# A change to a kernel

A Trainium2 kernel in raw Bass. Each change is traced through the code before it is run; then its result is given, and at the end why.

## The inputs

From the reference program:

~~~python
D_MODEL = 1024
BATCH = 1
SEQ = 512
DEPTH = 2
DEC_BATCH = 8
DEC_SEQ = 1
PAST_LEN = 1024
PAGE_SIZE = 128
N_HEADS = 16
HEAD_DIM = 64
KV_HEADS_A = 4
KV_HEADS_B = 2
G_A = N_HEADS // KV_HEADS_A
G_B = N_HEADS // KV_HEADS_B
IDX_HEADS = 8
IDX_DIM = 64
TOPK_MAX = 256
WINDOW = 128
Q_BLOCK = 128
N_BUCKETS = 32
MAX_DISTANCE = 128
D_FF = 4 * D_MODEL
ALPHA = (2 * DEPTH) ** 0.25
BETA = (8 * DEPTH) ** -0.25
N_A_LAYERS = (DEPTH + 1) // 2
N_B_LAYERS = DEPTH // 2
LN_EPS = 1e-5
NEG = -1e30
ATTN_SCALE = HEAD_DIM ** -0.5
IDX_SCALE = IDX_HEADS ** -0.5 * IDX_DIM ** -0.5
A_SIZES = [N_HEADS * HEAD_DIM, KV_HEADS_A * HEAD_DIM, KV_HEADS_A * HEAD_DIM, IDX_HEADS * IDX_DIM, IDX_DIM, IDX_HEADS]
A_IN = sum(A_SIZES)
A_SPLIT_POINTS = [int(c) for c in np.cumsum(A_SIZES)[:-1]]
B_SIZES = [N_HEADS * HEAD_DIM, KV_HEADS_B * HEAD_DIM, KV_HEADS_B * HEAD_DIM]
B_IN = sum(B_SIZES)
B_SPLIT_POINTS = [int(c) for c in np.cumsum(B_SIZES)[:-1]]
~~~

The reference program's inputs, by name, type and shape:

~~~text
x_prompt: float32 [1, 512, 1024]
x_sample: float32 [8, 1, 1024]
cache_k: float32 [1, 80, 128, 4, 64]
cache_v: float32 [1, 80, 128, 4, 64]
cache_idx_k: float32 [1, 80, 128, 64]
state_win_k: float32 [1, 8, 128, 2, 64]
state_win_v: float32 [1, 8, 128, 2, 64]
page_table: int32 [8, 8]
rel_bias_table: float32 [32, 16]
a_w_in: float32 [1, 1024, 2120]
a_w_out: float32 [1, 1024, 1024]
a_idx_ln_g: float32 [1, 64]
a_idx_ln_b: float32 [1, 64]
b_w_in: float32 [1, 1024, 1280]
b_w_out: float32 [1, 1024, 1024]
b_sink: float32 [1, 16]
ln1_g: float32 [2, 1024]
ln1_b: float32 [2, 1024]
ln2_g: float32 [2, 1024]
ln2_b: float32 [2, 1024]
mlp_w1: float32 [2, 1024, 4096]
mlp_w2: float32 [2, 4096, 1024]
~~~

## The kernel

This version passes the check below. Parts that the changes do not touch are left out, as marked.

~~~python
from contextlib import ExitStack
import math
import numpy as np
import concourse.bass as bass
from concourse import mybir
F32 = mybir.dt.float32
F32R = mybir.dt.float32r
I32 = mybir.dt.int32
ALU = mybir.AluOpType
ACT = mybir.ActivationFunctionType
AXX = mybir.AxisListType.X
P = 128
D = 1024
KT = D // P
# ... lines 15 to 33 left out
A_IN, A_OUT, MLP0, B_IN, B_OUT, MLP1, U_END = 0, 14, 22, 86, 96, 104, 168
CHUNKS = 4
SKEW = 768
POOL_LO = (8, 16)
LO_SKIP = POOL_LO[1] - POOL_LO[0]
# ... lines 39 to 56 left out
A11, A12, S4, A22, S3, S1, S2 = range(7)
BANK = {A12: 0, S4: 1, A22: 2, S3: 3, S1: 4, S2: 5, A11: 6}
HOME = (4, 0, 5, 1, 6, 2, 7, 3)
class Sevens:
# ... lines 61 to 66 left out
    def products(self, p, block):
        order = (S4, A11, S3, S1, S2) if p == 0 else (A11, S4, S3, S1, S2)
        return 5 * self.pair(p) + order.index(block) + 1
    def splits(self, p, block):
        return 4 * self.pair(p) + {A11: 1, S4: 2, S3: 3, S1: 4, S2: 4}[block]
# ... lines 72 to 150 left out
def program(nc, io):
    with ExitStack() as ctx:
# ... lines 153 to 195 left out
        WHI = place("WHI", [P, 2, KT, P], F32R)
        WLO = place("WLO", [P, 2, KT, P], F32R)
# ... lines 198 to 201 left out
        WRAW = place("WRAW", [P, 3, KT, P], at=words[0])
# ... lines 203 to 271 left out
        slot_hi = (WHI[:, 0], WHI[:, 1], WQ[:, 0], WK[:, 0],
                   WBT[:, 0:KT, 0:P], WBT[:, 0:KT, P:2 * P])
        slot_lo = (WLO[:, 0], WLO[:, 1], WQ[:, 1], WK[:, 1],
# ... lines 275 to 287 left out
        raw_in = [sem("raw_in0"), sem("raw_in1")]
# ... lines 289 to 300 left out
        hi_done = sem("hi_done")
        lo_pool, lo_dve = sem("lo_pool"), sem("lo_dve")
# ... lines 303 to 340 left out
        blk_hi, blk_lo, s_sum, prod = sem("blk_hi"), sem("blk_lo"), sem("s_sum"), sem("prod")
# ... lines 342 to 344 left out
        def wait_product(eng, sv, p, block):
            if block in (A12, A22):
# ... lines 347 to 384 left out
        def load_values(eng, q, numbers):
            eng.wait_ge(unit_done, A_OUT)
# ... lines 387 to 400 left out
        def _(sp):
            def load_unit(u, slot):
                sp.dma_start(WRAW[:, slot, :, :].rearrange("p k m -> p (k m)"),
# ... lines 404 to 432 left out
            with sp.Fori(1, POOL_LO[0] // 2) as i:
                for s in range(2):
                    early(i, s)
            early(POOL_LO[0] // 2, 0)
# ... lines 437 to 442 left out
            early(POOL_LO[0] // 2, 1)
# ... lines 444 to 449 left out
            for u in range(POOL_LO[0] + 2, POOL_LO[1]):
                sp.wait_ge(lo_pool, u - 1 - POOL_LO[0])
                load_unit(u, u % 2)
                some = late[2 * (u - POOL_LO[0] - 2):][:2]
# ... lines 454 to 460 left out
            sp.wait_ge(lo_pool, LO_SKIP)
            for s in range(2):
                load_unit(POOL_LO[1] + s, s)
# ... lines 464 to 472 left out
            with sp.Fori(POOL_LO[1] // 2 + 1, B_IN // 2 + 4) as i:
# ... lines 474 to 494 left out
                for q in range(4):
                    sp.wait_ge(x_odd, 24 + 4 * g + q + 1)
                    k, c = slice(2 * q, 2 * q + 2), slice(TG * g, TG * g + TG)
                    sp.dma_start(io["yT"][:, k, c], X32[:, k, c]).then_inc(outs, 16)
            sp.wait_ge(outs, 16 * (9 + 8))
        @block.gpsimd
        def _(pool):
            nc.gpsimd.memset(NAT[:, 4, :], 0.0).then_inc(z_nat, 1)
            nc.gpsimd.memset(QB[:], 0.0).then_inc(z_qb, 1)
            pool.wait_ge(pt_in, 16)
            for half in range(2):
                for c in range(4 - half * IDX_SP):
                    for pg in range(NPG):
                        load_index_page(pool, half, c, pg, idx_in)
            def low_part(u, slot):
                pool.wait_ge(hi_done, u + 1)
                nc.gpsimd.tensor_tensor(WLO[:, slot], WRAW[:, slot], WHI[:, slot].bitcast(F32),
                                        ALU.subtract).then_inc(lo_pool, 1)
            for n in (6, 7):
                for pg in range(NPG):
                    load_page(pool, n, pg)
            numbers = page_numbers(pool, 1, V_HALF + V_LATE)
            pool.wait_ge(ds_mm, 3)
            nc.gpsimd.memset(QB[:], 0.0).then_inc(z_qb, 1)
            for pg in range(4):
                load_page(pool, 3, pg)
            for u in range(POOL_LO[0], A_OUT):
                low_part(u, u % 2)
                if u < POOL_LO[0] + 4:
# ... lines 524 to 531 stand in the diff
                                        CST[:, C_WIN:C_WIN + 2 * P], ALU.add
                                        ).then_inc(bwin, 1)
        @block.tensor
        def _(pe):
            def unit(u, slot, hi, lo, waits=None, apart=False):
                w_hi, w_lo = (RNH, RNL) if apart else (WHI, WLO)
                for k in range(KT):
                    if waits and k in waits:
                        waits[k]()
                    for w, parts in ((w_hi, (hi, lo)), (w_lo, (hi,))):
                        tile = w[:, S1 + k // 4, k % 4, :] if apart else w[:, slot, k, :]
                        for x in parts:
                            for g in range(2):
                                mm = pe.matmul(PS[:, 2 * slot + g, 0:TG], tile,
                                               x[:, k, TG * g:TG * g + TG],
                                               start=(k == 0 and w is w_hi and x is hi),
                                               stop=(k == KT - 1 and w is w_lo))
                    if u == A_OUT - 1 and k == KT // 2 - 1:
                        mm.then_inc(x_used, 1)
                mm.then_inc(unit_done, 1)
            def wait_kv(n):
                pl = KV_PLACE[n]
                by_sp, by_pool, by_act = kv_wait(n)
                if by_sp:
                    pe.wait_ge(kv_sp[pl], by_sp)
                if by_pool:
                    pe.wait_ge(kv_pool[pl], by_pool)
                if by_act:
                    pe.wait_ge(kv_act[pl], by_act)
            def wait_lo(u):
                if u < POOL_LO[0]:
                    pe.wait_ge(lo_dve, u + 1)
                elif u < POOL_LO[1]:
                    pe.wait_ge(lo_pool, u + 1 - POOL_LO[0])
# ... lines 566 to 576 left out
            def first_mean(n, ev):
                pe.wait_ge(ev_dve, ev + 1)
# ... lines 579 to 582 left out
            def stats(n, g, ev):
                pe.wait_ge(sqs_done, 9 * n + (6, 9)[g])
                if g == 0:
                    pe.wait_ge(q_ev, 4 * n + 4)
                else:
                    pe.wait_ge(ev_dve, ev + 8)
                c = slice(TG * g, TG * g + TG)
                pe.matmul(PS[:, 4 * g, 0:TG], ones, YS[:, c], start=True, stop=False)
                pe.matmul(PS[:, 4 * g + 1, 0:TG], ones, SQS[:, c], start=True, stop=False)
                pe.matmul(PS[:, 4 * g, 0:TG], ones, YA[:, KT - 1, c], start=False, stop=True)
                pe.wait_ge(sq_done, 12 * n + (8, 12)[g])
                pe.matmul(PS[:, 4 * g + 1, 0:TG], ones, SQQ[:, 1, :], start=False, stop=True
                          ).then_inc(stat_mm, 1)
            def last_units(n, b, hi, lo, ev, waits=None, first=None):
                if first:
                    first()
                for j in range(1 if first else 0, 4):
                    wait_lo(b + j)
                    if ev + j > 1:
                        pe.wait_ge(ev_dve, ev + j - 1)
                    unit(None, j % 2, hi, lo,
                         waits if j == 0 else {2: lambda: first_mean(n, ev)} if j == 1 else None)
                for j in range(4):
                    wait_lo(b + 4 + j)
                    pe.wait_ge(ev_dve, ev + 3 + j // 2)
                    for k in range(KT):
                        part(j, LAST_SLOTS[j], k, 0, hi, lo, half_done)
                for j in range(4):
                    for k in range(KT):
                        if j == 0 and k == 6:
                            stats(n, 0, ev)
                        part(4 + j, LAST_SLOTS[j], k, 1, hi, lo, unit_done)
            def first_quad(n, u, ev):
                def x_there(g, q):
                    pe.wait_ge(x_lo, 8 * n + 4 * g + q + 2)
                def lower_half(q, js):
                    for j in js:
                        if q == 0:
                            wait_lo(u + j)
                        for k in (2 * q, 2 * q + 1):
                            part(j, FIRST_SLOTS[j], k, 0, XH, XL)
                x_there(0, 0)
# ... lines 625 to 633 stand in the diff
                for js, qs in ((range(4), (0, 1)), (range(2), (2, 3)), (range(2, 4), (2, 3))):
                    for q in qs:
                        x_there(1, q)
                        for j in js:
                            for k in (2 * q, 2 * q + 1):
                                part(4 + j, FIRST_SLOTS[j], k, 1, XH, XL, unit_done)
            def mlp(n, base, ev_base):
                hbase = 0 if base == MLP0 else 32
                def two(j, apart=False):
                    for s in range(2):
                        pe.wait_ge(lo_dve, j + (s + base + 1 - LO_SKIP))
                        pe.wait_ge(ev_dve, j + (s + ev_base - 1))
                        unit(None, s, XH, XL, apart=apart and s == 1)
                def first_half(c, i0):
                    if c < SEVEN:
                        if i0 < 3:
                            with pe.Fori(i0, 3) as i:
                                two(c * 16 + i * 2)
                        two(c * 16 + 6, apart=True)
                    else:
                        with pe.Fori(i0, 4) as i:
                            two(c * 16 + i * 2)
                def hidden_there(c):
                    waits = {k: (lambda k=k: pe.wait_ge(hl_done, c * 8 + (hbase + k + 1)))
                             for k in (5, 6, 7)}
                    waits[0] = lambda: pe.wait_ge(hl_done, c * 8 + (hbase + 5))
                    return waits
                layer = hbase // 32
                def sevens(c):
                    sv = Sevens(base, layer, c)
                    ev = ev_base + 16 * c
                    lower, upper = slice(0, TG), slice(TG, TOK)
                    operand = {A11: (HH[:, 0:4, lower], HL[:, 0:4, lower]),
                               S1: (HH[:, 0:4, upper], HL[:, 0:4, upper]),
                               A12: (HH[:, 4:8, lower], HL[:, 4:8, lower]),
                               S4: (HH[:, 4:8, upper], HL[:, 4:8, upper]),
                               S3: (HHX[:, 0], HLX[:, 0]), S2: (HHX[:, 1], HLX[:, 1]),
                               A22: (HHX[:, 2], HLX[:, 2])}
                    def weights_there(p, block):
                        if block in (A12, A22):
# ... lines 674 to 676 left out
                    def bank_there(p, block):
                        q = sv.pair(p)
                        if block in (A12, S4):
                            pe.wait_ge(ev_dve, ev + 7 + 2 * p)
                        elif block in (A22, S3):
                            pe.wait_ge(ev_dve, ev + 8 + 2 * p)
                        elif block == A11 and p == 0:
                            pe.wait_ge(ev_dve, ev + 7)
# ... lines 685 to 688 left out
                    def hidden_block(p, block, k):
# ... lines 690 to 693 left out
                        elif block in (A12, S4):
# ... lines 695 to 697 left out
                    def product(p, block, ks):
# ... lines 699 to 709 left out
                        if ks[-1] == 3:
                            mm.then_inc(unit_done if block in (A12, A22) else prod, 1)
                    whole, three, last = (0, 1, 2, 3), (0, 1, 2), (3,)
                    product(0, A11, three)
                    product(0, A12, whole)
                    product(0, S4, whole)
# ... lines 716 to 738 left out
            def prompt_attention(tn, ktile, vtile, between=None, masked=False, ahead=None):
                n0 = tn.n0
                def logits(i):
# ... lines 742 to 744 left out
                    if tn.by_pair:
                        pe.wait_ge(ev_act, A_OUT + 4 + p)
# ... lines 747 to 958 left out
            last_units(0, A_OUT, XH, XL, 0)
# ... lines 960 to 965 left out
            def input_tiles(j):
# ... lines 967 to 973 left out
                if k0 == 0:
                    wait_lo(B_IN + l)
                    pe.wait_ge(ev_act, A_OUT + l if l > 4 else A_OUT + 2)
                for k in range(k0, k0 + 4):
                    for w, parts in ((WHI, (XH, XL)), (WLO, (XH,))):
                        for x in parts:
                            for g in range(2):
                                mm = pe.matmul(PS[:, g, 0:TG], w[:, l % 2, k, :],
                                               x[:, k, TG * g:TG * g + TG],
                                               start=(k == 0 and w is WHI and x is XH),
                                               stop=(k == KT - 1 and w is WLO))
# ... lines 985 to 1026 left out
            stats(3, 1, 136)
        @block.scalar
        def _(act):
            def high_part(u, slot, static=True):
# ... lines 1031 to 1034 left out
                nc.scalar.activation(WHI[:, slot], WRAW[:, slot], ACT.Copy).then_inc(hi_done, 1)
            def banks(slot):
                return PS[:, 2 * slot:2 * slot + 2, 0:TG]
            def mlp(n, base, ev_base, nxt):
# ... lines 1039 to 1042 left out
                def rectify(c, m, amid=None, after_high=None):
# ... lines 1044 to 1052 left out
                    if amid:
                        amid()
# ... lines 1055 to 1058 left out
                def hidden_sevens(c, j, amid=None, late=None, after_high=None):
                    g, m = SEVEN * layer + c, HOME[j]
                    rectify(c, j, amid, after_high)
# ... lines 1062 to 1078 left out
                def last_of_eight(u):
                    act.wait_ge(raw_in[u % 2], 16 * (u // 2 + 1))
                    nc.scalar.activation(RNH[:, S1:S2 + 1].rearrange("p s k m -> p (s k) m"),
                                         WRAW[:, u % 2], ACT.Copy).then_inc(hi_done, 1)
# ... lines 1083 to 1085 left out
                def block_high(sv, p, block):
                    q, at = sv.pair(p), sv.slot(p, block)
                    if p and block != A11:
                        wait_product(act, sv, p - 1, {A12: A22, S1: S2}.get(block, block))
                    elif p > 1:
                        wait_product(act, sv, p - 2, A11)
                    if block == A11:
                        raw_there(sv, p, A11)
                        nc.scalar.activation(RNH[:, at], WRAW[:, 0, 0:4], ACT.Copy
                                             ).then_inc(blk_hi, 1)
                    elif block == A12:
                        raw_there(sv, p, A12)
                        raw_there(sv, p, A22)
                        nc.scalar.activation(RNH[:, A12:A22 + 1:A22 - A12], WRAW[:, 0:2, 4:8],
                                             ACT.Copy).then_inc(hi_done, 2)
                    elif block == S1:
                        act.wait_ge(s_sum, 3 * q + 2)
                        nc.scalar.activation(RNH[:, S1:S2 + 1], SRAW[:], ACT.Copy
                                             ).then_inc(blk_hi, 1)
                    else:
                        act.wait_ge(s_sum, 3 * q + (1 if block == S3 else 3))
                        nc.scalar.activation(RNH[:, at],
                                             WRAW[:, 2, 0:4] if block == S3 else WRAW[:, 2, 4:8],
                                             ACT.Copy).then_inc(blk_hi, 1)
# ... lines 1110 to 1120 left out
                                             ).then_inc(hh_done, 1)
                    def high_odd(m):
                        act.wait_ge(t_one, pair + HOME[m] + 1)
                        nc.scalar.activation(HH[:, HOME[m], :].rearrange("p (g t) -> p g t", g=2),
                                             HRAW[:, 0:2, :], ACT.Copy).then_inc(hh_done, 1)
                    def high_extra(m):
                        act.wait_ge(t_raw, pair + HOME[m] + 1)
                        nc.scalar.activation(HHX[:, :, HOME[m], :], TRAW[:], ACT.Copy
                                             ).then_inc(ht_done, 1)
                    relu(0)
                    start_sums(0, 0)
                    relu(1)
                    high_even(0)
                    start_sums(0, 2)
                    high_odd(1)
                    start_sums(0, 4)
                    relu(2)
                    start_sums(0, 6)
                    relu(3)
                    start_sums(1, 0, 2)
                    high_even(2)
                    start_sums(1, 4, 6)
                    high_extra(1)
                    high_odd(3)
                    return lambda: high_extra(3)
                for c in range(SEVEN):
                    sv = Sevens(base, layer, c)
                    amid, late = {}, {}
# ... lines 1149 to 1158 stand in the diff
                                      after_high if j == 4 else None)
                    for p in range(1, 4):
                        for block in (A11, A12, S4, S3, S1):
                            block_high(sv, p, block)
                    next_unit(base + 16 * c + 16)
                    next_unit(base + 16 * c + 17)
                for m in range(8):
                    hidden(SEVEN, m)
                    if m == 0 and layer == 0:
                        act.dma_start(BT[:, :, 256:512], bskew[:, :, 127 + 256:127 + 512]
                                      ).then_inc(bt_back, 16)
                act.wait_ge(comb, 7 * layer + 7)
                last_units(n + 1, base + 56, ev_base + 56, nxt)
            def last_units(n, b, ev, nxt):
                last = nxt == U_END
                def high(u, slot):
                    act.wait_ge(raw_in[u % 2], 16 * (u // 2 + 1))
                    nc.scalar.activation(slot_hi[slot], WRAW[:, u % 2], ACT.Copy
                                         ).then_inc(hi_done, 1)
                def square(out, src):
                    nc.scalar.activation(out, src, ACT.Square).then_inc(sq_done, 1)
                def square_half(g, j):
                    if g == 0:
                        act.wait_ge(q_ev, 4 * n + j + 1)
                        if j >= 2:
                            act.wait_ge(sqs_done, 9 * n + 2 + j)
                    else:
                        act.wait_ge(ev_dve, ev + 5 + j)
                        if j >= 2:
                            act.wait_ge(sqs_done, 9 * n + 5 + j)
                    square(SQQ[:, j % 2, :], YA[:, 4 + j, TG * g:TG * g + TG])
# ... lines 1190 to 1232 left out
                square(SQS[:], YA[:, 0, :])
                act.wait_ge(ev_dve, ev + 2)
                square(SQA[:], YA[:, 1, :])
                high(b + 5, 3)
                act.wait_ge(unit_done, b + 3)
                high(b + 6, 0)
                act.wait_ge(ev_dve, ev + 3)
                square(SQB[:], YA[:, 2, :])
                act.wait_ge(unit_done, b + 4)
                high(b + 7, 1)
                act.wait_ge(ev_dve, ev + 4)
                act.wait_ge(sqs_done, 9 * n + 1)
                square(SQA[:], YA[:, 3, :])
                if not last:
                    high(nxt, 4)
                square_half(0, 0)
                if not last:
                    high(nxt + 1, 5)
                for j in range(1, 4):
                    square_half(0, j)
                delta_square(0)
                root(0)
                if not last:
                    act.wait_ge(unit_done, b + 5)
                    high(nxt + 2, 2)
                odd(0, 0)
                x_high(0, 0)
                odd(0, 1)
# ... lines 1261 to 1271 stand in the diff
                odd(0, 3)
                x_high(0, 3)
                root(1)
                if not last:
                    act.wait_ge(unit_done, b + 8)
                    high(nxt + 4, 0)
                    high(nxt + 5, 1)
                for q in range(4):
                    odd(1, q)
                    x_high(1, q)
            def prompt_attention(tn, sink, between=None, evict=None, split=None):
                n0 = tn.n0
                def exps(i):
                    t, p, pairs, lo, hi = tn.steps[i]
                    act.wait_ge(smx, n0 + i + 1)
                    for j, (e, g, at) in enumerate(tn.heads_at(i)):
                        x = tn.pb[i % 3][:, at:at + (hi - lo) * P]
                        ins = nc.scalar.activation(x, x, ACT.Exp, bias=NMX[:, i % 3, j:j + 1],
                                                   accum_out=SM[:, i % 3, j:j + 1])
                    if sink:
                        x = SKE[:, i % 3, 0:2 * pairs]
                        ins = nc.scalar.activation(x, x, ACT.Exp)
                    ins.then_inc(pexp, 1)
                def turned(i):
                    t, p, pairs, lo, hi = tn.steps[i]
                    w = pairs * (hi - lo) * P
                    act.wait_ge(pt_mm, n0 + i + 1)
                    if i >= 2:
# ... lines 1300 to 1360 left out
            for u in range(STATIC_UNITS):
# ... lines 1362 to 1379 left out
                if u == A_OUT - 1:
                    load_first_values(act, 2, numbers)
                act.wait_ge(unit_done, u + 1)
                if u + 2 < A_OUT:
# ... lines 1384 to 1431 left out
            def sample_a(i):
# ... lines 1433 to 1439 left out
                if i in (14, 15):
                    high_part(A_OUT + i - 14, i - 14)
# ... lines 1442 to 1455 left out
            last_units(0, A_OUT, 0, MLP0)
# ... lines 1457 to 1498 left out
        def _(dve):
# ... lines 1500 to 1505 left out
            def low_part(u, slot):
                if isinstance(u, int):
                    dve.wait_ge(hi_done, u + 1)
                V.tensor_tensor(WLO[:, slot], WRAW[:, slot], WHI[:, slot].bitcast(F32),
                                ALU.subtract).then_inc(lo_dve, 1)
            def banks(slot):
                return PS[:, 2 * slot:2 * slot + 2, 0:TG]
            def mlp(n, base, ev_base, nxt):
# ... lines 1514 to 1523 left out
                def hidden_low(c, j, src):
                    m = j if c == SEVEN else HOME[j]
                    dve.wait_ge(hh_done, sq0 + 8 * c + j + 1)
                    V.tensor_tensor(HL[:, m, :].rearrange("p (g t) -> p g t", g=2), src,
                                    HH[:, m, :].bitcast(F32).rearrange("p (g t) -> p g t", g=2),
                                    ALU.subtract).then_inc(hl_done, 1)
                def next_low(c, m):
                    if m < 5 and not (c == 0 and m < 4) or c == SEVEN:
                        low_part(base + 16 * c + m + 2, m % 2)
                s32 = S32[:].rearrange("p (g t) -> p g t", g=2)
                def hidden_sevens(c, j, amid=None):
                    g, m = SEVEN * layer + c, HOME[j]
                    done = ev_base + 16 * c + j + 1
                    if m >= 4:
# ... lines 1538 to 1540 left out
                        if amid:
                            amid()
# ... lines 1543 to 1552 left out
                    if amid:
                        amid()
                    extra_low(c, m)
                def odd_difference():
                    V.tensor_tensor(HRAW[:, 1, :], HRAW[:, 2, :], HRAW[:, 0, :], ALU.subtract
                                    ).then_inc(t_one, 1)
                def odd_sums():
                    after(V.tensor_tensor(TRAW[:, 0, :], HRAW[:, 2, :], S32[:, halves[1]],
                                          ALU.subtract))
                    after(V.tensor_tensor(TRAW[:, 1, :], HRAW[:, 0, :], TRAW[:, 0, :],
                                          ALU.subtract))
                    V.tensor_tensor(TRAW[:, 2, :], S32[:, halves[0]], TRAW[:, 1, :],
                                    ALU.subtract).then_inc(t_raw, 1)
                def extra_low(c, m):
# ... lines 1567 to 1570 left out
                    V.tensor_tensor(HLX[:, :, m, :], TRAW[:], HHX[:, :, m, :].bitcast(F32),
                                    ALU.subtract).then_inc(tl_done, 1)
# ... lines 1573 to 1601 left out
                def weight_sum(sv, p, block):
                    q = sv.pair(p)
                    a12, a22 = WRAW[:, 0, 4:8], WRAW[:, 1, 4:8]
                    if block == S3:
                        u = sv.unit(p, A22)
                        dve.wait_ge(raw_in[u % 2], 16 * (u // 2 + 1))
                        dve.wait_ge(raw_in[(u - 1) % 2], 16 * ((u - 1) // 2 + 1))
                        if q:
                            dve.wait_ge(blk_lo, 4 * q)
                        V.tensor_tensor(WRAW[:, 2, 0:4], WRAW[:, 1, 0:4], WRAW[:, 0, 0:4],
                                        ALU.subtract).then_inc(s_sum, 1)
                    elif block == S1:
                        dve.wait_ge(s_sum, 3 * q + 1)
                        V.tensor_tensor(SRAW[:].rearrange("p s k m -> p s (k m)"),
                                        WRAW[:, 1:3, 0:4].rearrange("p s k m -> p s (k m)"),
                                        a22.rearrange("p (o k) m -> p o (k m)", o=1).broadcast_to(
                                            [P, 2, 4 * P]), ALU.add).then_inc(s_sum, 1)
                    else:
                        dve.wait_ge(s_sum, 3 * q + 2)
                        V.tensor_tensor(WRAW[:, 2, 4:8], a12, SRAW[:, 1], ALU.subtract
                                        ).then_inc(s_sum, 1)
                def block_low(sv, p, block):
                    at = sv.slot(p, block)
                    if block == A12:
                        both = slice(A12, A22 + 1, A22 - A12)
                        dve.wait_ge(hi_done, sv.unit(p, A22) + 1)
                        V.tensor_tensor(RNL[:, both], WRAW[:, 0:2, 4:8], RNH[:, both].bitcast(F32),
                                        ALU.subtract).then_inc(lo_dve, 2)
                        return
                    dve.wait_ge(blk_hi, sv.splits(p, block))
                    if block == S1:
                        at, src = slice(S1, S2 + 1), SRAW[:]
                    else:
                        src = {A11: WRAW[:, 0, 0:4], S4: WRAW[:, 2, 4:8], S3: WRAW[:, 2, 0:4]}[block]
                    V.tensor_tensor(RNL[:, at], src, RNH[:, at].bitcast(F32), ALU.subtract
                                    ).then_inc(blk_lo, 1)
                def take(sv, p, block):
                    last = {A12: S4, A22: S3, S1: S2}.get(block, block)
                    wait_product(dve, sv, p, block)
                    wait_product(dve, sv, p, last)
                    src = PS[:, BANK[block]:BANK[last] + 1, 0:TG]
                    if block in (A12, A22):
                        to = YA[:, 2 * p + (block == A22), :].rearrange("p (g t) -> p g t", g=2)
                    else:
                        to = SUM1[:, p:p + 1, :] if block == A11 else SUM56[:, p]
                    if sv.c == 0 and block in (A11, S1):
                        ins = V.tensor_copy(to, src)
                    else:
                        ins = V.tensor_tensor(to, to, src, ALU.add)
                    ins.then_inc(ev_dve if block in (A12, A22) else acc, 1)
                for c in range(SEVEN):
                    sv = Sevens(base, layer, c)
                    def last_of_eight():
                        u = base + 16 * c + 7
                        dve.wait_ge(hi_done, u + 1)
                        both = slice(S1, S2 + 1)
                        V.tensor_tensor(RNL[:, both].rearrange("p s k m -> p (s k) m"),
                                        WRAW[:, u % 2],
                                        RNH[:, both].bitcast(F32).rearrange(
# ... lines 1661 to 1666 stand in the diff
                    for j in range(4 if c == 0 else 0, 8):
                        next_low(c, j)
                        if c == 0 and j == 5:
                            extra_low(0, 1)
                            after(V.tensor_tensor(YA[:, 1::2, halves[0]], YA[:, 1::2, halves[0]],
                                                  YA[:, 1::2, halves[1]], ALU.subtract))
                        if j == 6:
# ... lines 1674 to 1681 stand in the diff
                    for p in range(4):
                        more = p < 3
                        first = base + 16 * c + 16
                        if p == 0:
                            block_low(sv, 1, A11)
                            weight_sum(sv, 1, S3)
                            take(sv, 0, A12)
                            weight_sum(sv, 1, S1)
                            take(sv, 0, A11)
                            weight_sum(sv, 1, S4)
                        else:
                            take(sv, p, A11)
                            if more:
                                block_low(sv, p + 1, A11)
                                weight_sum(sv, p + 1, S3)
                                weight_sum(sv, p + 1, S1)
                            else:
                                low_part(first, 0)
                            take(sv, p, A12)
                            if more:
                                weight_sum(sv, p + 1, S4)
                            else:
                                low_part(first + 1, 1)
                        if more:
                            block_low(sv, p + 1, A12)
                        take(sv, p, A22)
                        if more:
                            block_low(sv, p + 1, S4)
                            block_low(sv, p + 1, S3)
                        take(sv, p, S1)
                        if more:
                            block_low(sv, p + 1, S1)
# ... lines 1714 to 1730 left out
            def last_units(n, b, ev, residual, nxt):
                last = nxt == U_END
                def low(u, slot):
                    dve.wait_ge(hi_done, u + 1)
                    V.tensor_tensor(slot_lo[slot], WRAW[:, u % 2], slot_hi[slot].bitcast(F32),
                                    ALU.subtract).then_inc(lo_dve, 1)
                def halves(ap):
                    return ap.rearrange("p (g t) -> p g t", g=2)
                def shift(k0, k1):
                    y = YA[:, k0:k1, :]
                    mp = MP[:].rearrange("p (o t) -> p o t", o=1).broadcast_to([P, k1 - k0, TOK])
                    if residual:
                        ins = V.scalar_tensor_tensor(out=y, in0=X32[:, k0:k1, :],
                                                     scalar=float(ALPHA), in1=mp,
                                                     op0=ALU.mult, op1=ALU.subtract)
                    else:
                        ins = V.tensor_tensor(y, y, mp, ALU.subtract)
# ... lines 1748 to 1753 left out
                def half_tile(g, j):
                    dve.wait_ge(half_done if g == 0 else unit_done,
                                4 * n + j + 1 if g == 0 else b + 5 + j)
                    ya = YA[:, 4 + j, TG * g:TG * g + TG]
                    if g == 0 and j == 0:
                        dve.wait_ge(pre_done, 4 * n + 4)
                    V.tensor_tensor(ya, ya, PS[:, 4 * g + j, 0:TG], ALU.add
                                    ).then_inc(ev_dve if g else q_ev, 1)
# ... lines 1762 to 1773 left out
                def half_y(g, j):
                    dve.wait_ge(ev_dve if g else q_ev, ev + 5 + j if g else 4 * n + j + 1)
                    add_y(4 + j, slice(TG * g, TG * g + TG))
                def half_square(g, j):
                    add_square(SQQ[:, j % 2, :], slice(TG * g, TG * g + TG), (5, 9)[g] + j)
                def variance(g):
                    c = slice(TG * g, TG * g + TG)
                    dve.wait_ge(dsq, 2 * n + g + 1)
                    V.tensor_tensor(RSTD[:, c], PS[:, 4 * g + 1, 0:TG], SQA[:, c], ALU.subtract
                                    ).then_inc(var_d, 1)
                def centre(g, q):
# ... lines 1785 to 1788 left out
                    V.tensor_tensor(y, y, d, ALU.subtract).then_inc(dev, 1)
# ... lines 1790 to 1809 left out
                def x_low(g, q):
# ... lines 1811 to 1815 left out
                    V.tensor_tensor(XL[:, k, c], X32[:, k, c], XH[:, k, c].bitcast(F32),
                                    ALU.subtract).then_inc(x_lo, 1)
# ... lines 1818 to 1830 left out
                dve.wait_ge(ev_dve, ev + 1)
                V.tensor_tensor(YA[:, 0, :], YA[:, 0, :], MP[:], ALU.subtract
# ... lines 1833 to 1838 left out
                dve.wait_ge(ev_dve, ev + 2)
# ... lines 1840 to 1847 left out
                dve.wait_ge(ev_dve, ev + 3)
# ... lines 1849 to 1853 left out
                dve.wait_ge(ev_dve, ev + 4)
                add_y(3, whole)
                half_tile(0, 0)
                add_square(SQA[:], whole, 4)
                if not last:
                    low(nxt, 4)
                half_tile(0, 1)
                half_y(0, 0)
                half_square(0, 0)
                if not last:
                    low(nxt + 1, 5)
                half_y(0, 1)
                half_square(0, 1)
                half_tile(0, 2)
                half_y(0, 2)
                half_square(0, 2)
                half_tile(0, 3)
                variance(0)
                centre(0, 0)
                inverse(0)
                norm(0, 0)
                even(0, 0)
                centre(0, 1)
                norm(0, 1)
                x_low(0, 0)
                even(0, 1)
                if not last:
                    low(nxt + 2, 2)
                half_tile(1, 0)
                half_tile(1, 1)
                x_low(0, 1)
                half_y(1, 0)
# ... lines 1886 to 1897 stand in the diff
                centre(0, 3)
                norm(0, 3)
                x_low(0, 2)
                even(0, 3)
                variance(1)
                centre(1, 0)
                x_low(0, 3)
                inverse(1)
                norm(1, 0)
                even(1, 0)
                for q in range(1, 4):
                    centre(1, q)
                    norm(1, q)
                    x_low(1, q - 1)
                    even(1, q)
                if not last:
                    low(nxt + 4, 0)
                x_low(1, 3)
                if not last:
                    low(nxt + 5, 1)
            def prompt_attention(tn, sink, between=None, split=None):
                n0 = tn.n0
                def softmax_in(i):
                    t, p, pairs, lo, hi = tn.steps[i]
                    w = (hi - lo) * P
                    dve.wait_ge(qk_mm, n0 + i + 1)
                    if i >= 3:
                        dve.wait_ge(pt_mm, n0 + i - 2)
# ... lines 1926 to 1941 left out
                    if sink:
# ... lines 1943 to 1945 left out
                        V.tensor_tensor(SKE[:, i % 3, 0:2 * pairs].rearrange(
                            "p (e j) -> p e j", e=2), sk, mx2, ALU.subtract)
# ... lines 1948 to 1970 left out
                def out_low(i):
# ... lines 1972 to 1974 left out
                    V.tensor_tensor(tn.out_lo[:, m, c], PS[:, 6 + i % 2, 0:pairs * P].rearrange(
                        "p (g q) -> p g q", q=P), tn.out_hi[:, m, c].bitcast(F32), ALU.subtract
# ... lines 1977 to 2002 left out
            V.tensor_tensor(XL[:], X32[:], XH[:].bitcast(F32), ALU.subtract).then_inc(x_lo, 1)
            for u in range(2):
                low_part(u, u)
# ... lines 2006 to 2026 left out
            after(V.tensor_tensor(z, NAT[:, :, 0:HD], over_d(KMV[:, :, 0]), ALU.subtract))
# ... lines 2028 to 2052 left out
            for u in range(2, 6):
                low_part(u, u % 2)
            def to_mask(sc, mask):
                return V.tensor_scalar(mask, sc, -2.0e38, NEG, ALU.is_gt, ALU.mult)
            for n, (t, h) in enumerate(items):
                if n == 8:
                    low_part(6, 0)
# ... lines 2060 to 2098 left out
            low_part(7, 1)
# ... lines 2100 to 2154 left out
                return ins
            dve.wait_ge(ev_act, 10)
            queries(0, 4).then_inc(qb_ready, 1)
            dve.wait_ge(ev_act, A_OUT - 1)
            queries(4, 7)
            dve.wait_ge(ev_act, A_OUT)
            queries(7, 8).then_inc(qb_ready, 1)
            prompt_rounds(5)
            def sample_max(n, logits, sink):
                dve.wait_ge(dl_mm, n)
                if n == 1:
                    after(V.tensor_tensor_reduce(out=PD[:], in0=logits, in1=MSK[:], scale=1.0,
                                                 scalar=TAKEN, op0=ALU.add, op1=ALU.max,
                                                 accum_out=DST[:, 0:1]))
                else:
                    after(V.tensor_reduce(DST[:, 0:1], logits, AXX, ALU.max))
                if sink:
                    after(V.tensor_tensor(DST[:, 0:1], DST[:, 0:1], SND[:], ALU.max))
                V.tensor_scalar(DST[:, 1:2], DST[:, 0:1], -1.0, None, ALU.mult).then_inc(d_mx, 1)
            def sample_normalise(n, probs, sink):
                dve.wait_ge(d_exp, n)
                if sink:
                    after(V.tensor_tensor(DST[:, 2:3], DST[:, 2:3], DST[:, 3:4], ALU.add))
                after(V.reciprocal(DST[:, 2:3], DST[:, 2:3]))
                V.tensor_scalar(probs, probs, DST[:, 2:3], None, ALU.mult).then_inc(d_p, 1)
            sample_max(1, PSF[:, 2048:2048 + 1025], False)
            prompt_rounds(1)
            sample_normalise(1, PD[:], False)
# ... lines 2183 to 2188 stand in the diff
                    prompt_halves(2 if 6 <= i < 12 else 1)
                if i == 1:
                    dve.wait_ge(do_hi, 1)
                    for gp in range(2):
                        for e in range(2):
                            r = slice(HD * e, HD * e + HD)
                            src = PS[r, 7, :].rearrange("p (q g s y) -> p g y q s", q=2, g=2,
                                                        s=4)
                            m, h = slice(4 * gp, 4 * gp + 4), 8 * gp + 4 * e
                            def turned(ap):
                                return ap.rearrange("p m (q s) -> p m q s", q=2)
                            ins = V.tensor_tensor(turned(XL[r, m, SEQ:TOK]),
                                                  src[:, gp, h:h + 4, :, :],
                                                  turned(XH[r, m, SEQ:TOK].bitcast(F32)),
                                                  ALU.subtract)
                    ins.then_inc(do_lo, 1)
            prompt_attention(turns_a, False, sample_a)
            last_units(0, A_OUT, 0, True, MLP0)
            mlp(1, MLP0, 8, B_IN)
            dve.wait_ge(bwin, NH)
            def next_low(j):
                if j % 2 == 0 and j <= 10 or j == 17:
                    low_part(B_IN + 5 + min(j, 12) // 2, (min(j, 12) // 2 + 1) % 2)
            qbv = QBB[:].rearrange("p (b x) -> p b x", x=144)
            def sample_b(i):
                if i == 2:
                    V.memset(QBB[:], 0.0).then_inc(z_qb, 1)
                if i == 4:
# ... lines 2217 to 2219 left out
                if i == 9:
                    dve.wait_ge(ev_act, A_OUT + 10)
# ... lines 2222 to 2231 left out
                if i == 15:
                    dve.wait_ge(do_hi, 2)
                    for e in range(2):
                        r = slice(HD * e, HD * e + HD)
                        src = PS[r, 1, P:2 * P].rearrange("p (b j) -> p j b", b=DB)
                        ins = V.tensor_tensor(HL[r, :, SEQ:TOK], src[:, 8 * e:8 * e + 8, :],
                                              HH[r, :, SEQ:TOK].bitcast(F32), ALU.subtract)
# ... lines 2239 to 2324 left out
~~~

## The check

Each version is built for the chip and then run in the instruction-level simulator with its race detector on. The run must end, and the outputs must be finite and agree with the reference within bounds. A version can fail by a data race, a semaphore race, a deadlock, NaN or inf, wrong values, a read of memory that it has not written, or a refusal by the build. The simulator fills memory that was never written with NaN and refuses most reads of bytes that still belong to an earlier tile. The race detector takes semaphore waits and drains, with what follows from them, as order. Queue order serves between TensorE's matmuls and transposes, except in the row-tile case below; on another engine it does not order a compute instruction's write after an earlier compute instruction's read, whatever the distance. It also counts as data races, when nothing orders them, two engines on one PSUM bank and 32-partition quadrant, reads included; two matmuls from different row tiles of one tiling mode into one bank and quadrant; and two Pool instructions in which different Q7 cores both read or both write the same 16 partitions, the cores being counted from each operand's start partition. A wait on an engine's compute instruction covers its earlier compute instructions. Most reads of SBUF or PSUM bytes last written under another tensor's name are refused, padding included.

## Change 1, to the kernel above

~~~diff
--- before.py
+++ after.py
@@ -524,8 +524,6 @@
                     load_page(pool, 3, 4 + u - POOL_LO[0])
             load_first_values(pool, 1, numbers)
             load_values(pool, 1, numbers)
-            for u in range(A_OUT, POOL_LO[1]):
-                low_part(u, u % 2)
             pool.wait_ge(bt_back, 16)
             for h in range(NH):
                 nc.gpsimd.tensor_tensor(BT[:, h, 256:512], BT[:, h, 256:512],
@@ -625,9 +623,9 @@
                 lower_half(0, (0, 1, 2))
                 x_there(0, 1)
                 lower_half(1, (0, 1, 2))
+                stats(n, 1, ev)
                 lower_half(0, (3,))
                 lower_half(1, (3,))
-                stats(n, 1, ev)
                 for q in (2, 3):
                     x_there(0, q)
                     lower_half(q, range(4))
@@ -1149,10 +1147,10 @@
                     after_high = first_tiles() if c == 0 else None
                     amid[4] = lambda: last_of_eight(base + 16 * c + 7)
                     late[5] = lambda: block_high(sv, 0, A11)
+                    amid[6] = lambda: block_high(sv, 0, A12)
                     amid[7] = lambda: block_high(sv, 0, S1)
                     for j in range(4 if c == 0 else 0, 8):
                         if j == 7:
-                            block_high(sv, 0, A12)
                             block_high(sv, 0, S4)
                             block_high(sv, 0, S3)
                         hidden_sevens(c, j, amid.get(j), late.get(j),
@@ -1261,11 +1259,11 @@
                 x_high(0, 1)
                 square_half(1, 0)
                 square_half(1, 1)
+                square_half(1, 2)
+                square_half(1, 3)
                 if not last:
                     act.wait_ge(unit_done, b + 6)
                     high(nxt + 3, 3)
-                square_half(1, 2)
-                square_half(1, 3)
                 odd(0, 2)
                 x_high(0, 2)
                 delta_square(1)
@@ -1661,6 +1659,7 @@
                                             "p s k m -> p (s k) m"),
                                         ALU.subtract).then_inc(lo_dve, 1)
                     amid = {4: last_of_eight, 5: lambda: block_low(sv, 0, A11),
+                            6: lambda: (weight_sum(sv, 0, S4), block_low(sv, 0, A12)),
                             7: lambda: block_low(sv, 0, S1)}
                     if c == 0:
                         first_tiles()
@@ -1674,8 +1673,6 @@
                             weight_sum(sv, 0, S3)
                             weight_sum(sv, 0, S1)
                         if j == 7:
-                            weight_sum(sv, 0, S4)
-                            block_low(sv, 0, A12)
                             block_low(sv, 0, S4)
                             block_low(sv, 0, S3)
                         hidden_sevens(c, j, amid.get(j))
@@ -1886,12 +1883,12 @@
                 half_square(1, 0)
                 half_y(1, 1)
                 half_square(1, 1)
+                half_tile(1, 2)
+                half_y(1, 2)
+                half_tile(1, 3)
+                half_square(1, 2)
                 if not last:
                     low(nxt + 3, 3)
-                half_tile(1, 2)
-                half_y(1, 2)
-                half_square(1, 2)
-                half_tile(1, 3)
                 centre(0, 2)
                 norm(0, 2)
                 even(0, 2)
@@ -2183,6 +2180,12 @@
             dve.wait_ge(d_p, 1)
             V.tensor_scalar(DG[:], ident, PD[:, 1024:1025], None, ALU.mult).then_inc(dg_done, 1)
             def sample_a(i):
+                if i in (14, 15):
+                    u = A_OUT + i - 14
+                    dve.wait_ge(lo_pool, A_OUT - POOL_LO[0])
+                    dve.wait_ge(hi_done, u + 1)
+                    V.tensor_tensor(WLO[:, u % 2], WRAW[:, u % 2], WHI[:, u % 2].bitcast(F32),
+                                    ALU.subtract).then_inc(lo_pool, 1)
                 if i == -1:
                     prompt_rounds(7)
                 elif i >= 2:
~~~

### Trace

1. The hunks, in order.
 - Pool: `low_part` for units 14 and 15 is removed (WLO, WRAW, `lo_pool`).
 - PE `first_quad`: `stats(n, 1, ev)` moves ahead of `lower_half(0, (3,))` and `lower_half(1, (3,))` (banks 4, 5; `stat_mm`).
 - ACT `mlp`: `block_high(sv, 0, A12)` moves from the start of j=7 into `amid[6]` (RNH slots 1 and 3, `hi_done`).
 - ACT `last_units`: `square_half(1, 2)` and `(1, 3)` move ahead of `high(nxt + 3, 3)` (SQQ, `sq_done`).
 - DVE `mlp`, two hunks: `weight_sum(sv, 0, S4)` and `block_low(sv, 0, A12)` move into `amid[6]` (WRAW[:, 2, 4:8], RNL slots 1 and 3, `s_sum`, `lo_dve`).
 - DVE `last_units`: `half_tile(1, 2)`, `half_y(1, 2)`, `half_tile(1, 3)`, `half_square(1, 2)` now precede `low(nxt + 3, 3)`.
 - DVE `sample_a`: at i = 14, 15 it makes the low parts of units 14, 15 and increments `lo_pool`.

2. `lo_pool` counts. A_OUT is 14 and POOL_LO is (8, 16), so Pool now makes units 8 to 13, six increments. DVE makes the 7th and 8th. Can a wait be met by the wrong increment? DVE executes `dve.wait_ge(lo_pool, A_OUT - POOL_LO[0])`, which is 6, before its first increment, so values 1 to 6 come from Pool alone and 7 and 8 from DVE in order. PE's `wait_lo(14)` asks for 7 and `wait_lo(15)` for 8. SP's load of u=15 asks for 6, and `sp.wait_ge(lo_pool, LO_SKIP)` asks for 8. All are still reached and the two engines' increments are ordered.

3. Data for units 14 and 15 on DVE. It writes WLO[:, 0], which Pool last wrote for unit 12 and PE read in unit 12. The Pool write is ordered by `lo_pool` 6. For the PE read: DVE waits `hi_done` 15, given by ACT's `high_part(14, 0)` in its `sample_a(14)`. ACT's static loop has passed `act.wait_ge(unit_done, u + 1)` with u = 13, so unit_done 14 was met. Units 12 and 13 are both finished. WRAW[:, 0] was read by ACT behind its raw_in wait, and DVE follows through `hi_done`. Operands are SBUF, with the same dtypes as DVE's own `low_part`. SP reuses WRAW only after `lo_pool` 8.

4. Can DVE at `sample_a(14)` wait on an ACT that waits on DVE? ACT issues unit 14's high part at the same index i, after lines 1433 to 1439, which are left out, as is the place of `between` in both loops. The raw data arrives without DVE: SP's load of 14 needs `lo_pool` 5 and of 15 needs 6, both from Pool. No printed wait closes a cycle; the left-out order keeps some doubt.

5. The Pool queue after the removal: `pool.wait_ge(bt_back, 16)` follows. ACT starts that DMA inside the first `mlp`, when `hidden(SEVEN, 0)` is done. The removed `hi_done` waits concerned only WLO, and the BT additions still sit behind the DMA's full count.

6. PE `stats(n, 1, ev)` earlier. It waits `sqs_done` 9n+9, `ev_dve` ev+8 and `sq_done` 12n+12. Do any of these need PE to have passed `lower_half(0, (3,))`? On DVE, 9n+9 is `half_square(1, 2)` and ev+8 is `half_tile(1, 3)`, which needs unit_done b+8, incremented before `first_quad`. On ACT, 12n+12 is `square_half(1, 3)`. Both now lie before their `nxt + 3` weight work, and neither needs PE's fourth unit. PE's earlier `x_there(0, 1)` needs `x_low(0, 1)`, which DVE issues before `half_y(1, 0)`. No cycle.

7. Banks in that place. `stats` with g=1 writes banks 4 and 5. Their last readers are `half_tile(1, 0)` and `(1, 1)`, covered by ev+8. The neighbouring lower-half products go to banks 0 to 3, judging by `part(j, ...)` and `half_tile`'s `4 * g + j`; the body of `part` is left out. Upper products `part(4 + j, ...)` still follow `x_there(1, q)`, hence `variance(1)`. The Trainium skill's PSUM page says first_mm clears bits of its own bank only, so the open groups in banks 0 to 2 keep their sums.

8. ACT and DVE in `last_units`, g=1.
 - DVE: `half_tile(1, 2)` gives ev+7, `half_y(1, 2)` waits for it, `half_tile(1, 3)` gives ev+8, `half_square(1, 2)` consumes `sq_done` 12n+11, then `low(nxt + 3, 3)` waits `hi_done`.
 - ACT: `square_half(1, 2)` waits ev+7 and `sqs_done` 9n+7; `square_half(1, 3)` waits ev+8 and 9n+8, both from earlier DVE instructions; then `high`.
 
 Each wait's source precedes it in the partner's list, so this runs through.

9. Reads after writes on DVE here. The Trainium skill's VectorE page warns that the drain does not protect a same-engine read after write. `half_y(1, 2)` accumulates after `half_y(1, 1)`; its ev+7 wait is on `half_tile(1, 2)`, a later instruction, so it covers the earlier sum. `half_square(1, 2)` follows the ACT square that waited ev+7, and `half_tile(1, 2)` comes after `half_square(1, 1)`, so the running square is covered. SQQ[:, 0] is rewritten at j=2 only after `sqs_done` 9n+7, meaning `half_square(1, 0)` has read it. Similarly PE reads YS after 9n+9, which follows `half_y(1, 2)`.

10. The A12 move, c=0 and a later chunk. DVE at j=6 runs `weight_sum` S3 and S1, then `hidden_sevens(0, 6)`. HOME[6] = 7, so the `m >= 4` branch calls `amid`, the same branch j=4 uses. There S4 waits `s_sum` 3q+2 (given), reads a12 and SRAW, and `block_low` A12 waits `hi_done` for unit A22. ACT's `rectify` calls its `amid`. That block needs only raw data, which DVE's S3 already waited for.

11. Counting there. `hi_done` and `lo_dve` have unit 7 at `amid[4]`, then +2 for units 8 and 9. `next_low` at j=6 does nothing since m<5 fails for c < SEVEN, so order is unchanged. `blk_hi` and `blk_lo` do not count A12, and A11, S4, S3, S1 keep their order.

12. Does the earlier `lo_dve` let SP overwrite WRAW slots 0 and 1 too soon? Remaining p=0 reads are S4 and S3 from WRAW[:, 2] and S1 from SRAW. A11 (j=5) and all three sums precede `block_low` A12 on DVE; S4's inputs are read by the instruction just ahead and the `hi_done`-gated block carries the increment, covering it. ACT's own reads are ordered by `hi_done`. Nothing reads slots 0 and 1 late.

13. RNH/RNL slots 1 and 3 in a later chunk: their last readers were the previous chunk's p=3 products, which DVE's `take` and the present chunk's `unit_done` waits have passed. At c=0 the bytes under those names depend on placement lines left out; S1/S2 and A11 slots are already written at j=4 and 5.

14. Every printed dependency closes. The riskiest new access is DVE's write of WLO for units 14 and 15, closed by `dve.wait_ge(hi_done, u + 1)` behind ACT's unit_done 14 and by the `lo_pool` 6 wait. The remaining doubts are the left-out order of `between` (a hang) and aliases of RNH and RNL. The forecast is a pass.

Verdict before the run: it passes the check (chance of passing: 77 in 100).

### Result

The version passed the check.

## Why change 1 passed

A near version failed with a data race:

~~~text
RaceCondition: Single-core race (core 0)
WRITE(WRAW_83) without proper synchronization with prior op READ(WRAW_83) which is DVE instruction #604, but this WRITE is only synchronized with DVE instructions through #602. The current op is SDMA packets on HWDGE queue of SP (qSPDynamicHW) engines 0,1,2,3,4,5,6,7,8,9,10,11,12,13,14,15 (#141 on engine 0).
Prior Instruction I-14382 : DVE TensorTensor wait:S[s_sum]>=2 out=[dt.float32@WRAW_83_set+2560:[[3072, 128], [1, 512]]] in=[dt.float32@WRAW_83_set+512:[[3072, 128], [1, 512]], dt.float32@SRAW_115_set+512:[[1024, 128], [1, 512]]] op=AluOpType.subtract  update:S[s_sum]++1
[cut]
~~~

From that version to this one:

~~~diff
--- before.py
+++ after.py
@@ -1660,5 +1660,5 @@
                                         ALU.subtract).then_inc(lo_dve, 1)
                     amid = {4: last_of_eight, 5: lambda: block_low(sv, 0, A11),
-                            6: lambda: block_low(sv, 0, A12),
+                            6: lambda: (weight_sum(sv, 0, S4), block_low(sv, 0, A12)),
                             7: lambda: block_low(sv, 0, S1)}
                     if c == 0:
@@ -1674,5 +1674,4 @@
                             weight_sum(sv, 0, S1)
                         if j == 7:
-                            weight_sum(sv, 0, S4)
                             block_low(sv, 0, S4)
                             block_low(sv, 0, S3)
~~~

The riskiest move takes `block_low(sv, 0, A12)` into `amid[6]`. That block ends in `.then_inc(lo_dve, 2)`, which likely tells SP that WRAW slots 0 and 1 may be reloaded; the SP lines that wait are left out. `weight_sum(sv, 0, S4)` still reads `a12`, that is `WRAW[:, 0, 4:8]`. The line `6: lambda: (weight_sum(sv, 0, S4), block_low(sv, 0, A12))` issues that read ahead of the increment. By the stated rule of the check, a wait on an engine's compute instruction covers its earlier compute instructions.

The near version moved only `block_low` to `amid[6]` and left `weight_sum(sv, 0, S4)` at j = 7. Its message names the pair. The prior read, DVE #604, takes WRAW at +512 and SRAW at +512 and writes WRAW at +2560, which is the S4 subtraction 2 · 1024 + 512. The SP DMA was ordered only through DVE #602. Before the change both calls stood at j = 7, S4 first, so the same order protected it.

The remaining A11 and sum reads of slots 0 and 1 also come earlier: A11 at j = 5, S3 and S1 ahead of `hidden_sevens` at j = 6. The later S4 and S3 splits read `WRAW[:, 2]`, and S1's reads SRAW.

On a chip. No chip run of this version is shown, and a pass in the simulator leaves that open.

The trace in hindsight. Step 12 decided it: it asked whether the earlier `lo_dve` frees slots 0 and 1 too soon and found S4's read just ahead of the increment. Steps 4, 7 and 13 rested partly on left-out lines: where `between` is called, the body of `part`, and the placement of RNH and RNL. Step 12 also took from left-out lines that SP's reload waits on `lo_dve`; the near version's message supports it without naming the semaphore. The pass settles, for the simulator, the open doubts about a hang at `sample_a(14)` and about aliases at c = 0.

To carry over. When a semaphore increment that frees a staging buffer is moved earlier on an engine, list every read of that buffer on the same engine and check that each is still issued before the instruction carrying the increment.
